# A change to a kernel

A Trainium2 kernel in raw Bass. Each change is traced through the code before it is run; then its result is given, and at the end why.

## The inputs

From the reference program:

~~~python
D_MODEL = 1024
BATCH = 1
SEQ = 512
DEPTH = 2
GRID_W = 64
CTX_LEN = 256
N_MIXERS = 2
EXPAND = 2
D_BRANCH = EXPAND * D_MODEL
FNET_GROUPS = 8
FNET_GROUP_DIM = D_BRANCH // FNET_GROUPS
RET_QK_DIM = 256
RET_HEADS = D_MODEL // RET_QK_DIM
RET_V_DIM = D_BRANCH // RET_HEADS
RET_CHUNK = 128
RET_IN_DIM = 2 * RET_HEADS * RET_QK_DIM + 2 * D_BRANCH
ROPE_BASE = 10000.0
EPS = 1e-6
N_FNET_LAYERS = (DEPTH + 1) // 2
N_RET_LAYERS = DEPTH // 2
kernel_name = 'hybrid_fnet_retention_dit_trunk'
_drawn_inputs = setup_inputs
def setup_inputs(seed: int = 0) -> dict:
    key = jax.random.key(seed)
    ks = jax.random.split(key, 16)
    f32 = jnp.float32
    nrm = lambda k, s: jax.random.normal(k, s, f32)
    return {
        'x': nrm(ks[0], (BATCH, SEQ, D_MODEL)),
        'c': nrm(ks[1], (BATCH, D_MODEL)),
        'ctx': nrm(ks[2], (BATCH, CTX_LEN, D_MODEL)),
        'c_ctx': nrm(ks[3], (D_MODEL,)),
        'norm_g': 1.0 + 0.02 * nrm(ks[4], (DEPTH, D_MODEL)),
        'ada_w': nrm(ks[5], (DEPTH, D_MODEL, 3 * D_MODEL)) * (0.5 * D_MODEL ** -0.5),
        'ada_b': 0.01 * nrm(ks[6], (DEPTH, 3 * D_MODEL)),
        'fnet_w_in': nrm(ks[7], (N_FNET_LAYERS, D_MODEL, 2 * D_BRANCH)) * D_MODEL ** -0.5,
        'fnet_w_out': nrm(ks[8], (N_FNET_LAYERS, D_BRANCH, D_MODEL)) * D_BRANCH ** -0.5,
        'ret_w_in': nrm(ks[9], (N_RET_LAYERS, D_MODEL, RET_IN_DIM)) * D_MODEL ** -0.5,
        'ret_w_out': nrm(ks[10], (N_RET_LAYERS, D_BRANCH, D_MODEL)) * D_BRANCH ** -0.5,
        'ret_decay': (-5.0 - jnp.arange(RET_HEADS, dtype=f32))[None, None, :]
                     + 0.1 * nrm(ks[11], (N_RET_LAYERS, 2, RET_HEADS)),
        'final_g': 1.0 + 0.02 * nrm(ks[12], (D_MODEL,)),
    }
def setup_inputs(seed=0):
    import zlib
    import numpy as np
    out = dict(_drawn_inputs(seed))
    spreads = {}
    factors = {'norm_g': 6.865, 'ada_b': 4.977, 'final_g': 2.888}
    for name, (base, spread) in spreads.items():
        noise = np.random.default_rng([zlib.crc32(name.encode()), seed]).standard_normal(out[name].shape)
        drawn = base * np.exp(spread * noise) if base else spread * noise
        out[name] = __import__('jax').numpy.asarray(drawn.astype(out[name].dtype))
    for name, factor in factors.items():
        out[name] = (out[name] * factor).astype(out[name].dtype)
    return out
~~~

## The kernel

This version passes the check below. Parts that the changes do not touch are left out, as marked.

~~~python
from contextlib import ExitStack
import numpy as np
import concourse.bass as bass
from concourse import mybir
F32 = mybir.dt.float32
F32R = mybir.dt.float32r
I32 = mybir.dt.int32
ALU = mybir.AluOpType
ACT = mybir.ActivationFunctionType
P = 128
D = 1024
KT = D // P
LAT, CTX = 512, 256
TOK = LAT + CTX
TT = TOK // P
DB = 2048
FT = DB // P
GROUPS, GDIM = 8, 256
HEADS, QK, DV = 4, 256, 512
GRID_W = 64
ROPE_BASE = 10000.0
EPS = 1e-6
HALF = LAT // 2 + 1
# ... lines 24 to 34 stand in the diff
HEAD_PER = 12
SLOT_OUT1 = SLOT_HEAD + HEAD_PER * HEADS
SLOTS = SLOT_OUT1 + 2 * KT
RAW_BUFS = 3
CHUNKS = 4 + GROUPS
V_BANK = (0, 2, 3, 4, 5, 1)
POOL_TILES = 3
DONE0 = 4
# ... lines 43 to 53 stand in the diff
    buf = (n + first) % bufs
    return buf, 16 * (before[buf] + n // bufs + 1)
def raw_step(phase, per_iteration):
    return 16 * (per_iteration // PHASES[phase][1])
def dft_tables():
    p = np.arange(P)[:, None, None]
    def phase(tiles, cols, n):
# ... lines 61 to 68 stand in the diff
    ctx = np.concatenate([np.cos(phase(2, np.arange(CHALF), CTX)),
# ... lines 70 to 75 stand in the diff
    pos = np.arange(LAT)
    ang = np.concatenate([freqs[:, None] * (pos // GRID_W)[None, :].astype(np.float32),
                          freqs[:, None] * (pos % GRID_W)[None, :].astype(np.float32)], 0)
# ... lines 79 to 87 stand in the diff
            return ctx.enter_context(nc.sbuf_tensor(name, shape, dt))
        def sem(name):
            return ctx.enter_context(nc.semaphore(name))
        ring = sb("ring", [P, 2, 2, SLOT], F32R)
# ... lines 92 to 95 left out
        xreg = sb("xreg", [P, 2 * KT * NF])
        gate = sb("gate", [P, FT * TOK])
        raw = sb("raw", [P, RAW_BUFS, SLOT])
# ... lines 99 to 104 left out
        ones = sb("ones", [P, P])
# ... lines 106 to 110 left out
        banks = ctx.enter_context(nc.psum_tensor("banks", [P, 8 * 512], F32))
        def bank(b, n=512, off=0, parts=P):
            return banks[0:parts, 512 * b + off:512 * b + off + n]
        def f32(ap):
            return ap.bitcast(F32)
        def one(ap, i):
            return ap[:, bass.ds(i, 1), :].rearrange("p a n -> p (a n)")
# ... lines 118 to 136 left out
        hf = [[hreg[:, (2 * part + kind) * KT * NF:(2 * part + kind + 1) * KT * NF].rearrange(
            "p (k n) -> p k n", k=KT) for kind in range(2)] for part in range(2)]
        ident = gate[:, TT * D:TT * D + P]
        diag = gate[:, TT * D + P:TT * D + P + TOK].rearrange("p (t n) -> p t n", t=TT)
        rstd0 = gate[:, TT * D + P + TOK:TT * D + P + 2 * TOK]
        y3 = xreg[:, :].rearrange("p (g n) -> p g n", g=GROUPS)
        tables = [wreg[:, TABLE_COLS * i:TABLE_COLS * (i + 1)] for i in range(2)]
        at = [0]
        def take(a, b):
            v = wreg[:, at[0]:at[0] + a * b].rearrange("p (a b) -> p a b", a=a)
            at[0] += a * b
# ... lines 148 to 165 stand in the diff
            o = (kk % 8) * 2 * TOK + part * TOK
            return r[:, o:o + TOK]
# ... lines 168 to 191 left out
        s_small, s_decay, s_feat = sem("small_in"), sem("decay_in"), sem("feat_in")
        s_tok = sem("token_tables_in")
        s_x = [sem(f"x_tokens_in{i}") for i in range(TT)]
        s_raw = [sem(f"raw_in{i}") for i in range(RAW_BUFS)]
        s_xt, s_rope, s_out = sem("x_columns_in"), sem("rope_in"), sem("out_stored")
        s_xl2, s_xc2 = sem("xl_again"), sem("xc_again")
        s_row = sem("nyq_row_in")
        ones_set, ident4_set, ident_set = sem("ones_set"), sem("ident4_set"), sem("ident_set")
        eps_set = sem("eps_set")
# ... lines 201 to 208 stand in the diff
        rows_done, rows_tr, mod_copied = sem("rows_done"), sem("rows_tr"), sem("mod_copied")
        turning = sem("turning")
        mods, shift_done = sem("mods_done"), sem("shift_done")
        hf_hi, hf_lo = sem("h_transform_hi"), sem("h_transform_lo")
# ... lines 213 to 220 stand in the diff
        scaled, sum_sq_done = sem("x_scaled"), sem("sum_sq_done")
# ... lines 222 to 240 left out
        def _(sp):
            def load(phase, n, t):
                bufs = PHASES[phase][1]
                buf = raw_at(phase, n)[0]
                sp.wait_ge(split_done, 2 * t + (2 - 2 * bufs + SPLIT0))
                sp.dma_start(raw[:, buf, :], stream[t]).then_inc(s_raw[buf], 16)
            sp.dma_start(small[:, :], small_in).then_inc(s_small, 16)
            sp.dma_start(dk[:, 0, :], decay_in.partition_broadcast(P)).then_inc(s_decay, 16)
            sp.dma_start(xreg[:, 0:FEAT_COLS], tables_in[:, 0:FEAT_COLS]).then_inc(s_feat, 16)
            for t in range(2):
                load("start", t, t)
            for t in range(TT):
                if t == 3:
# ... lines 254 to 264 stand in the diff
            with sp.Fori(0, KT) as j:
                for n in range(2):
                    load("out0", n, 2 * j + (SLOT_OUT0 + n))
# ... lines 268 to 273 left out
            for m in range(KT):
                if m < POOL_TILES:
                    sp.wait_ge(out_pool, m + 1)
                    src = tmp_t[:, m, 0:LAT]
                else:
                    sp.wait_ge(out_vec, m - POOL_TILES + 1)
                    src = x3[:, m, :]
                sp.dma_start(out[m], src).then_inc(s_out, 16)
            sp.wait_ge(s_out, 16 * KT)
        @block.gpsimd
        def _(pool):
# ... lines 285 to 329 left out
            pool.memset(ones[:, :], 1.0).then_inc(ones_set, 1)
            pool.memset(ident4[:, :], 0.0).then_inc(ident4_set, 1)
            pool.wait_ge(ident4_set, 1)
# ... lines 333 to 338 stand in the diff
            pool.wait_ge(s_tok, 16)
            for a, b in ((FEAT_COLS, FEAT_COLS + 4 * NB), (FEAT_COLS + 4 * NB, TABLE_COLS)):
                pool.tensor_copy(tables[0][:, a:b], xreg[:, a:b]).then_inc(tab_hi, 1)
            pool.wait_ge(xs_lo, TT)
            pool.dma_start(tmp_t[:, :, 0:LAT],
# ... lines 344 to 360 stand in the diff
            for k in range(KT):
                pool.tensor_tensor(tmp_t[:, k, :], tmp_t[:, k, :], rstd0, ALU.mult).then_inc(x_normed, 1)
                pool.wait_ge(x_normed, k + 1)
# ... lines 364 to 371 stand in the diff
                    pool.wait_ge(z_done, 4 * p + (2 * half + 2 + 8))
                    if half:
                        pool.wait_ge(gated, 8 * p + 4)
                        for i in range(2):
                            pool.dma_start(y3[0:1, p, NF * i:NF * i + NF],
                                           nyq_p[p:p + 1, :]).then_inc(s_row, 16)
# ... lines 378 to 421 left out
            def head(h, first):
# ... lines 423 to 444 left out
        def _(act):
            def hi(phase, n, t, i=0, per=0):
                buf, landed = raw_at(phase, n)
                act.wait_ge(s_raw[buf], raw_step(phase, per) * i + landed if per else landed)
                for a in range(2):
# ... lines 450 to 459 stand in the diff
            act.activation(tables[0][:, 0:FEAT_COLS], xreg[:, 0:FEAT_COLS],
                           ACT.Copy).then_inc(tab_hi, 1)
            hi("start", 0, 0)
            hi("start", 1, 1)
            def x_root(t):
# ... lines 465 to 470 left out
                act.activation(tok_rstd[:, t:t + 1], tok_ss[:, t:t + 1], ACT.Sqrt, scale=1.0 / D,
                               bias=eps[:, :]).then_inc(tok_root, 1)
# ... lines 473 to 488 stand in the diff
                for dst, src, n in ((NF, 0, HALF - 2), (HALF, LAT // 2, CHALF),
                                    (NF + HALF - 2, LAT // 2 + CHALF, CHALF - 2)):
# ... lines 491 to 500 stand in the diff
            for k in range(KT):
# ... lines 502 to 529 stand in the diff
            def g_hi(kk):
                act.wait_ge(gated, 8 * (kk // 2) + 8)
                act.activation(g0(kk, 0), gate0[:, kk, :], ACT.Copy).then_inc(ghi, 1)
            def gates(jj, q, split=None, last=False):
                j = 2 * jj + q
                for n in range(2, Z_PER + 2):
                    if last and n >= Z_PER:
                        hi("out0", n - Z_PER, SLOT_OUT0 + n - Z_PER)
                    else:
                        hi("z", Z_PER * q + n, Z_PER * j + (SLOT_Z + n), jj, 2 * Z_PER)
                for half in range(2):
                    for a, b, src in ((0, LAT, bank(3 * q + half)),
                                      (LAT, TOK, bank(3 * q + 2, CTX, CTX * half))):
                        act.activation(one(gate0[:, :, a:b], 2 * j + half), src,
                                       ACT.Silu).then_inc(z_done, 1)
                if split is not None:
                    act.wait_ge(gated, 8 * split + 8)
                    for half in range(2):
# ... lines 548 to 553 stand in the diff
                gates(jj, 1, 2 * jj - 1)
            gates(3, 0)
            gates(3, 1, last=True)
# ... lines 557 to 564 left out
            def x1_tile(m, q):
                for v, (a, b, x) in enumerate(((0, LAT, x3), (LAT, TOK, xc3))):
                    act.wait_ge(x1_done, 2 * m + (v + 1 + 4))
                    act.wait_ge(acc_done, 2 * m + (v + 1))
                    act.activation(sq_t[:, q, a:b], one(x, m), ACT.Square).then_inc(sq_done, 1)
                    act.activation(one(tmp_t[:, :, a:b], m), one(x, m), ACT.Copy,
                                   scale=one(amul[:, 1, :, v:v + 1], m)).then_inc(scaled, 1)
# ... lines 572 to 621 left out
            def head(h, first=False, last=False):
# ... lines 623 to 715 left out
        def _(dve):
# ... lines 717 to 721 left out
            def lo(phase, n, t):
                buf = raw_at(phase, n)[0]
                for a in range(2):
                    c = slice(a * SLOT // 2, (a + 1) * SLOT // 2)
# ... lines 726 to 736 stand in the diff
                                  ALU.subtract).then_inc(tab_lo, 1)
            def copy_rows(c, used):
                dve.wait_ge(slot_done, 2 * used + (2 + DONE0))
                dve.wait_ge(rows_tr, c + 1)
                dve.tensor_copy(rows, bank(7, parts=4)).then_inc(rows_done, 1)
            def copy_mod(c):
                dve.wait_ge(rows_tr, c + 2)
                dve.tensor_copy(mod_t[:, bass.ds(4 * c, 4), :],
                                bank(6, 16).rearrange("p (t r) -> p t r", t=4)).then_inc(mod_copied, 1)
# ... lines 746 to 755 left out
            dve.sem_inc(split_done, SPLIT0)
            dve.sem_inc(rows_tr, 1)
            dve.sem_inc(ds_done, 2)
            dve.sem_inc(x1_done, 4)
            dve.sem_inc(acc_done, 3)
            dve.memset(eps[:, :], EPS).then_inc(eps_set, 1)
            dve.wait_ge(csf_done, 1)
            for v in range(2):
                c = csf[:, KT * v:KT * v + KT]
                link(dve.tensor_copy(cond[:, :, 2 * v], c))
                dve.tensor_tensor(cond[:, :, 2 * v + 1], c, f32(cond[:, :, 2 * v]),
                                  ALU.subtract).then_inc(cond_done, 1)
            table_lo(1, 0, FEAT_COLS)
            lo("start", 0, 0)
            lo("start", 1, 1)
            def x_rstd(t):
                dve.wait_ge(tok_root, t + 1)
# ... lines 773 to 780 stand in the diff
                dve.wait_ge(tok_rstd_done, t + 1)
# ... lines 782 to 787 left out
                dve.scalar_tensor_tensor(out=xs[1][:, t, :], in0=x_tok[:, t, :],
                                         scalar=tok_rstd[:, t:t + 1], in1=f32(xs[0][:, t, :]),
                                         op0=ALU.mult, op1=ALU.subtract).then_inc(xs_lo, 1)
                if t == 3:
# ... lines 792 to 799 stand in the diff
                dve.wait_ge(dft_done, k + 1)
                dve.tensor_copy(xf[:, k, 0:HALF], bank(2 * (k % 2), HALF)).then_inc(cosine_out, 1)
# ... lines 802 to 815 stand in the diff
            dve.wait_ge(sine_out, 3 * KT)
# ... lines 817 to 823 left out
            dve.tensor_tensor(hf[1][0][:, :, ends], shift0, f32(hf[0][0][:, :, ends]),
                              ALU.subtract).then_inc(shift_done, 1)
# ... lines 826 to 830 left out
            for k in range(KT):
                for v, kind, a, src, size in TRANSFORM_PARTS:
                    n += 1
                    dve.wait_ge(hf_hi, n)
                    dve.scalar_tensor_tensor(out=hf[1][kind][:, k, a:a + size],
                                             in0=xf[:, k, src:src + size],
# ... lines 837 to 866 stand in the diff
                                  ALU.subtract).then_inc(hlo_done, 1)
            def gates(jj, q, split=None, first=False, last=False):
                j = 2 * jj + q
                for n in range(2, Z_PER + 2):
                    if last and n >= Z_PER:
                        lo("out0", n - Z_PER, SLOT_OUT0 + n - Z_PER)
                    else:
                        lo("z", Z_PER * q + n, Z_PER * j + (SLOT_Z + n))
                    if n == Z_PER:
                        copy_rows(j + 4, Z_PER * j + (SLOT_Z + Z_PER - 1))
                if not first:
                    copy_mod(j + 3)
                if split is not None:
                    for half in range(2):
                        kk = 2 * split + half
                        dve.wait_ge(ghi, kk + 1)
# ... lines 883 to 888 stand in the diff
                gates(jj, 1, 2 * jj - 1)
            gates(3, 0)
            gates(3, 1, last=True)
            def g_lo(kk):
                dve.wait_ge(ghi, kk + 1)
                dve.tensor_tensor(g0(kk, 1), gate0[:, kk, :], f32(g0(kk, 0)),
                                  ALU.subtract).then_inc(glo, 1)
# ... lines 896 to 900 left out
            dve.wait_ge(mod_copied, CHUNKS + 1)
# ... lines 902 to 993 left out
            def head(h, first=False, last=False):
# ... lines 995 to 1132 left out
        def _(pe):
            def mm3(out, left, right, start, stop):
                pe.matmul(out, left[0], right[0], start=start, stop=False)
                pe.matmul(out, left[0], right[1], start=False, stop=False)
                return pe.matmul(out, left[1], right[0], start=False, stop=stop)
            def split(t, half):
                pe.wait_ge(split_done, 2 * t + (half + 1 + SPLIT0))
            def part_of(par, col, n=P):
                return tuple(ring[:, par, part, col:col + n] for part in range(2))
# ... lines 1142 to 1152 left out
            def project_pair(t, chunks, ready=None, between=None, shared=False, middle=None):
                for k in range(KT):
# ... lines 1155 to 1158 left out
                    if ready is not None:
                        pe.wait_ge(hlo_done, ready + k + 1)
# ... lines 1161 to 1165 left out
                    if k % 2:
                        last.then_inc(slot_done, 1)
                    if k == KT // 2 and between is not None:
# ... lines 1169 to 1187 stand in the diff
                    k = 2 * q + half
                    if k == 0:
# ... lines 1190 to 1194 left out
                    last.then_inc(slot_done, 1)
            def turn_rows(c):
                pe.wait_ge(rows_done, c + 2)
                pe.wait_ge(mod_copied, c + 1)
                pe.sem_inc(turning, 1)
                for i in range(4):
                    last = pe.transpose(bank(6, 4, 4 * i), rows[:, P * i:P * i + P], ident4[:, :])
                last.then_inc(rows_tr, 1)
# ... lines 1203 to 1210 stand in the diff
            for k in range(KT):
                if k >= 2:
# ... lines 1213 to 1217 left out
                for out, table, t0, n in ((bank(b, NB), lat_cos, 0, 4),
                                          (bank(b + 1, LAT // 2), lat_sin, 0, 4),
                                          (bank(b + 1, CTX, LAT // 2), ctx_tab, 4, 2)):
                    for t in range(n):
                        if k == 0:
                            pe.wait_ge(xs_lo, t0 + t + 1)
                        last = mm3(out, x_part(t0 + t), (table[0][:, t, :], table[1][:, t, :]),
                                   t == 0, t == n - 1)
# ... lines 1226 to 1268 stand in the diff
                pe.wait_ge(z_done, 4 * j + 4)
                lat, ctx_out = (3 * q, 3 * q + 1), 3 * q + 2
                def adaln_half():
                    if not first:
                        turn_rows(j + 3)
                    ada_slot(j + 4, 0, t + 1, 1)
                    ada_slot(j + 4, 1, t + 2, 0)
                project_pair(t, [both_chunks(bank(lat[i]), bank(ctx_out, CTX, CTX * i))
# ... lines 1277 to 1286 stand in the diff
                gates(jj, 1)
            def out_pair(t, chunks, g, ready, between=None, shared=False):
                for kk in range(FT):
                    if kk % 2 == 0:
                        split(t + kk // 4, kk // 2 % 2)
                    pe.wait_ge(glo, ready + kk + 1)
# ... lines 1293 to 1298 left out
                    if kk % 2:
                        last.then_inc(slot_done, 1)
# ... lines 1301 to 1331 left out
            def head(h, first=False):
# ... lines 1333 to 1409 left out
            pe.matmul(bank(0), ones[:, :], acc_t[:, 0:LAT], start=True, stop=True).then_inc(sum_sq_done, 1)
# ... lines 1411 to 1415 left out
def pairs(w, rows, cols):
    part = w[rows][:, cols]
    return [part[4 * P * i:4 * P * (i + 1)].reshape(4, P, 2 * P).transpose(1, 0, 2).reshape(P, SLOT)
            for i in range(len(rows) // (4 * P))]
def weight_stream(ada_w, fnet_in, fnet_out, ret_in, ret_out):
    i = np.arange(P)
    all_rows = np.arange(D)
# ... lines 1423 to 1437 stand in the diff
        slots += gates[0:1] + rows[0:2] + gates[1:2] + rows[2:4]
    order = np.concatenate(feats)
# ... lines 1440 to 1462 left out
def kernel(x, c, ctx, c_ctx, norm_g, ada_w, ada_b, fnet_w_in, fnet_w_out, ret_w_in, ret_w_out,
# ... lines 1464 to 1471 left out
    arrays = {
# ... lines 1473 to 1475 left out
        "small_in": np.concatenate([columns(c[0]), columns(c_ctx), columns(norm_g[0]),
                                    columns(norm_g[1]), columns(final_g), columns(ada_b[0]),
                                    columns(ada_b[1])], 1),
# ... lines 1479 to 1484 stand in the diff
    nc = bacc.Bacc("TRN2", target_bir_lowering=False, num_devices=1)
    args = [nc.dram_tensor(n, a.shape, F32, kind="ExternalInput").ap() for n, a in arrays.items()]
    out = nc.dram_tensor("out", (KT, P, LAT), F32, kind="ExternalOutput").ap()
# ... lines 1488 to 1490 left out
~~~

## The check

Each version is built for the chip and then run in the instruction-level simulator with its race detector on. The run must end, and the outputs must be finite and agree with the reference within bounds. A version can fail by a data race, a semaphore race, a deadlock, NaN or inf, wrong values, a read of memory that it has not written, or a refusal by the build. The simulator fills memory that was never written with NaN and refuses most reads of bytes that still belong to an earlier tile. The race detector takes semaphore waits and drains, with what follows from them, as order. Queue order serves between TensorE's matmuls and transposes, except in the row-tile case below; on another engine it does not order a compute instruction's write after an earlier compute instruction's read, whatever the distance. It also counts as data races, when nothing orders them, two engines on one PSUM bank and 32-partition quadrant, reads included; two matmuls from different row tiles of one tiling mode into one bank and quadrant; and two Pool instructions in which different Q7 cores both read or both write the same 16 partitions, the cores being counted from each operand's start partition. A wait on an engine's compute instruction covers its earlier compute instructions. Most reads of SBUF or PSUM bytes last written under another tensor's name are refused, padding included.

## Change 1, to the kernel above

~~~diff
--- before.py
+++ after.py
@@ -24,11 +24,11 @@
 CHALF = CTX // 2 + 1
 NF = HALF + CHALF
 NB = HALF + 1
-WCOLS = GDIM + 2
+FEAT_COLS = 2 * P + P + GROUPS
 SLOT = 1024
-SLOT_ADA0 = 2
+SLOT_ADA0 = 0
 SLOT_U = SLOT_ADA0 + 16
-SLOT_Z = SLOT_U + 2 * (GROUPS - 1)
+SLOT_Z = SLOT_U + 2 * GROUPS
 Z_PER = 6
 SLOT_OUT0 = SLOT_Z + Z_PER * GROUPS
 SLOT_HEAD = SLOT_OUT0 + 2 * KT
@@ -43,11 +43,11 @@
 SPLIT0 = 6
 PHASES = {
     "start": (0, 3, 0, (0, 0, 0)),
-    "u": (SLOT_U, 2, 0, (6, 6, 6)),
-    "z": (SLOT_Z, 3, 2, (13, 13, 6)),
-    "out0": (SLOT_OUT0, 2, 0, (29, 29, 22)),
-    "head": (SLOT_HEAD, 3, 2, (37, 37, 22)),
-    "out1": (SLOT_OUT1, 2, 0, (53, 53, 38)),
+    "u": (SLOT_U, 3, 1, (6, 5, 5)),
+    "z": (SLOT_Z, 3, 2, (11, 11, 10)),
+    "out0": (SLOT_OUT0, 2, 0, (27, 27, 26)),
+    "head": (SLOT_HEAD, 3, 2, (35, 35, 26)),
+    "out1": (SLOT_OUT1, 2, 0, (51, 51, 42)),
 }
 def raw_at(phase, n):
     _, bufs, first, before = PHASES[phase]
@@ -61,8 +61,9 @@
         rows = p + P * np.arange(tiles)[None, :, None]
         return 2 * np.pi * ((rows * np.asarray(cols)[None, None, :]) % n) / n
     k = np.arange(P)
-    feat = np.concatenate([np.cos(phase(2, k, GDIM)), np.sin(phase(2, k, GDIM)),
-                           np.cos(phase(2, [P], GDIM)), np.zeros((P, 2, 1))], 2) / np.sqrt(GDIM)
+    sign = np.cos(np.pi * k)[:, None]
+    feat = np.concatenate([np.cos(phase(1, k, GDIM))[:, 0], np.sin(phase(1, k, GDIM))[:, 0],
+                           np.zeros((P, GROUPS - 1)), sign, np.zeros((P, P))], 1) / np.sqrt(GDIM)
     lat_cos = np.cos(phase(4, np.arange(NB), LAT)) / np.sqrt(LAT)
     lat_sin = np.concatenate([np.sin(phase(4, np.arange(1, HALF - 1), LAT)),
                               np.zeros((P, 4, 1))], 2) / np.sqrt(LAT)
@@ -70,6 +71,10 @@
                           np.sin(phase(2, np.arange(1, CHALF - 1), CTX))], 2) / np.sqrt(CTX)
     return np.ascontiguousarray(np.concatenate(
         [t.reshape(P, -1) for t in (feat, lat_cos, lat_sin, ctx)], 1).astype(np.float32))
+def middle_table():
+    sign = np.cos(np.pi * np.arange(P))[None, None, :]
+    rows = np.eye(GROUPS)[:, :, None] * sign / np.sqrt(GDIM)
+    return np.ascontiguousarray(rows.reshape(GROUPS, GROUPS * P).astype(np.float32))
 def rope_tables():
     nf = QK // 4
     freqs = ROPE_BASE ** (-np.arange(nf, dtype=np.float32) / np.float32(nf))
@@ -79,9 +84,9 @@
     return np.ascontiguousarray(np.concatenate([np.cos(ang), np.sin(ang)], 1).astype(np.float32))
 TRANSFORM_PARTS = ((0, 0, 1, 1, HALF - 1), (1, 0, HALF + 1, HALF + 1, CHALF - 1),
                    (0, 1, 1, NF, HALF - 2), (1, 1, HALF + 1, NF + HALF - 2, CHALF - 2))
-FEAT_COLS = 2 * WCOLS
 TABLE_COLS = FEAT_COLS + 4 * NB + 4 * (LAT // 2) + 2 * CTX
-def build(nc, x_lat, x_ctx, x_rows, small_in, decay_in, stream, tables_in, rope_in, out):
+def build(nc, x_lat, x_ctx, x_rows, small_in, decay_in, stream, tables_in, middle_in, middle_w_in,
+          rope_in, out):
     ctx = ExitStack()
     with ctx:
         def sb(name, shape, dt=F32):
@@ -148,18 +153,23 @@
             return v
         feat, lat_cos, lat_sin, ctx_tab = [], [], [], []
         for _ in range(2):
-            feat.append(take(2, WCOLS))
+            feat.append(take(1, FEAT_COLS)[:, 0, :])
             lat_cos.append(take(4, NB))
             lat_sin.append(take(4, LAT // 2))
             ctx_tab.append(take(2, CTX))
         assert at[0] == 2 * TABLE_COLS
-        wf = [take(KT, WCOLS), take(KT, WCOLS)]
-        nyq_w = [take(KT, GROUPS), take(KT, GROUPS)]
+        u_s = [[take(2, NF), take(2, NF)] for _ in range(2)]
+        mid_w = [take(KT, GROUPS), take(KT, GROUPS)]
+        mid_rows = take(GROUPS, P)
+        mid_s = [take(1, NF)[:, 0, :], take(1, NF)[:, 0, :]]
         assert at[0] <= WREG
+        mid_rows_f = xreg[:, 4096:4096 + GROUPS * P].rearrange("p (g n) -> p g n", g=GROUPS)
+        mid_w_f = xreg[:, 5120:5120 + KT * GROUPS].rearrange("p (k g) -> p k g", k=KT)
         rows = dist[0:4, 0:512]
         nyq_p = dist[0:GROUPS, 512:512 + NF]
         tok_ss, tok_rstd = dist[:, TOK:TOK + TT], dist[:, TOK + 8:TOK + 8 + TT]
         shift0 = dist[:, TOK + 16:TOK + 32].rearrange("p (k v) -> p k v", v=2)
+        fold = gate[:, 9232:9232 + 2 * SLOT].rearrange("p (b n) -> p b n", b=2)
         q_f = gate[:, TT * D + P + 2 * TOK:TT * D + P + 2 * TOK + NF]
         def g0(kk, part):
             r = wreg if kk < 8 else hreg
@@ -201,8 +211,11 @@
         hi_done, split_done, slot_done = sem("hi_done"), sem("split_done"), sem("slot_done")
         csf_done, cond_done = sem("csf_done"), sem("cond_done")
         tab_hi, tab_lo = sem("table_hi_done"), sem("table_lo_done")
-        wf_mm, wf_hi, wf_lo = sem("wf_mm_done"), sem("wf_hi_done"), sem("wf_lo_done")
-        nyq_copied = sem("nyq_copied")
+        s_mid, mid_zero = sem("middle_in"), sem("middle_zeroed")
+        mid_hi, mid_lo, mid_mm = sem("middle_w_hi"), sem("middle_w_lo"), sem("middle_mm")
+        mid_s_hi, mid_s_lo = sem("middle_s_hi"), sem("middle_s_lo")
+        sum_done, diff_done = sem("fold_sum_done"), sem("fold_diff_done")
+        u_hi_done, u_lo_done, f_done = sem("u_hi_done"), sem("u_lo_done"), sem("features_done")
         tok_sq, tok_root, tok_rstd_done = sem("tok_sq_done"), sem("tok_root_done"), sem("tok_rstd")
         xs_hi, xs_hi_act, xs_lo = sem("x_hi_done"), sem("x_hi_by_scalar"), sem("x_lo_done")
         dft_done, sine_out, cosine_out = sem("dft_done"), sem("sine_out"), sem("cosine_out")
@@ -213,8 +226,8 @@
         diag_done, rstd_row_mm, rstd_row = sem("diag_done"), sem("rstd_row_mm"), sem("rstd_row")
         x_normed, h_made = sem("x_normed"), sem("h_made")
         hhi_done, hlo_done = sem("h_hi_done"), sem("h_lo_done")
-        u_done, q_copied, ds_done = sem("u_done"), sem("q_copied"), sem("ds_done")
-        nyq_mm, nyq_vec = sem("nyq_mm"), sem("nyq_vec")
+        q_copied, ds_done = sem("q_copied"), sem("ds_done")
+        nyq_vec = sem("nyq_vec")
         z_done, gated = sem("z_done"), sem("gated")
         ghi, glo = sem("g_hi_done"), sem("g_lo_done")
         x1_done, sq_done, acc_done = sem("x1_done"), sem("sq_done"), sem("acc_done")
@@ -254,11 +267,14 @@
                     sp.dma_start(xreg[:, FEAT_COLS:TABLE_COLS],
                                  tables_in[:, FEAT_COLS:TABLE_COLS]).then_inc(s_tok, 16)
                 sp.dma_start(x_tok[:, t, :], x_rows[t]).then_inc(s_x[t], 16)
+            sp.wait_ge(mid_zero, 3)
+            sp.dma_start(mid_rows_f[0:GROUPS, :, :],
+                         middle_in.rearrange("r (g n) -> r g n", g=GROUPS)).then_inc(s_mid, 16)
+            sp.dma_start(mid_w_f, middle_w_in.rearrange("p (k g) -> p k g", k=KT)).then_inc(s_mid, 16)
             for t in range(2, SLOT_U):
                 load("start", t, t)
-            with sp.Fori(0, GROUPS - 1) as j:
-                for n in range(2):
-                    load("u", n, 2 * j + (SLOT_U + n))
+            for n in range(2 * GROUPS):
+                load("u", n, SLOT_U + n)
             with sp.Fori(0, GROUPS) as j:
                 for n in range(Z_PER):
                     load("z", n, Z_PER * j + (SLOT_Z + n))
@@ -333,6 +349,9 @@
             pool.affine_select(out=ident4[:, :], in_=ident4[:, :], compare_op=ALU.not_equal,
                                fill=1.0, base=0, pattern=[[-1, 4]],
                                channel_multiplier=1).then_inc(ident4_set, 1)
+            pool.memset(mid_rows_f, 0.0).then_inc(mid_zero, 1)
+            for part in range(2):
+                pool.memset(f32(mid_s[part]), 0.0).then_inc(mid_zero, 1)
             pool.wait_ge(s_decay, 16)
             decay_first()
             pool.wait_ge(tab_hi, 1)
@@ -344,17 +363,22 @@
                            x_lat.rearrange("p (k t) -> p k t", k=KT)).then_inc(s_xt, 16)
             pool.dma_start(tmp_t[:, :, LAT:TOK],
                            x_ctx.rearrange("p (k t) -> p k t", k=KT)).then_inc(s_xt, 16)
-            def nyquist_weights(g):
-                pool.wait_ge(wf_lo, KT * g + KT)
-                for part in range(2):
-                    pool.tensor_copy(nyq_w[part][:, :, g:g + 1],
-                                     f32(wf[part][:, :, GDIM:GDIM + 1])).then_inc(nyq_copied, 1)
-            nyquist_weights(0)
+            def fold_sum(n):
+                buf, landed = raw_at("u", n)
+                pool.wait_ge(s_raw[buf], landed)
+                if n >= 2:
+                    pool.wait_ge(split_done, 2 * (SLOT_U + n - 2) + 1 + SPLIT0)
+                pool.tensor_tensor(fold[:, n % 2, 0:512], raw[:, buf, 0:512], raw[:, buf, 512:1024],
+                                   ALU.add).then_inc(sum_done, 1)
+            fold_sum(0)
+            fold_sum(1)
             pool.wait_ge(hf_lo, KT + 1)
             pool.memset(ident, 0.0).then_inc(ident_set, 1)
             pool.wait_ge(ident_set, 1)
             pool.affine_select(out=ident, in_=ident, compare_op=ALU.not_equal, fill=1.0, base=0,
                                pattern=[[-1, P]], channel_multiplier=1).then_inc(ident_set, 1)
+            fold_sum(2)
+            fold_sum(3)
             decay_second()
             pool.wait_ge(s_xt, 32)
             pool.wait_ge(rstd_row, 1)
@@ -364,8 +388,9 @@
                 for v, (a, b) in enumerate(((0, LAT), (LAT, TOK))):
                     pool.tensor_scalar(tmp_t[:, k, a:b], tmp_t[:, k, a:b], amul[:, 0, k, v:v + 1],
                                        mod0[:, k, v:v + 1], ALU.mult, ALU.add).then_inc(h_made, 1)
-                if k < KT - 1:
-                    nyquist_weights(k + 1)
+                if 2 * k + 5 < 2 * GROUPS:
+                    fold_sum(2 * k + 4)
+                    fold_sum(2 * k + 5)
             pool.wait_ge(nyq_vec, 1)
             def gate_group(p):
                 for half in range(2):
@@ -450,10 +475,13 @@
                     c = slice(a * SLOT // 2, (a + 1) * SLOT // 2)
                     act.wait_ge(slot_done, 2 * t + (a + 1 - 4 + DONE0))
                     act.activation(ring[:, n % 2, 0, c], raw[:, buf, c], ACT.Copy).then_inc(hi_done, 1)
-            def wf_hi_tiles(g, s):
-                for r in range(4 * s, 4 * s + 4):
-                    act.wait_ge(wf_mm, KT * g + r + 1)
-                    act.activation(wf[0][:, r, :], bank(4 + r % 4, WCOLS), ACT.Copy).then_inc(wf_hi, 1)
+            def fold_hi(n):
+                t = SLOT_U + n
+                for a in range(2):
+                    c = slice(a * SLOT // 2, (a + 1) * SLOT // 2)
+                    act.wait_ge((sum_done, diff_done)[a], n + 1)
+                    act.wait_ge(slot_done, 2 * t + (a + 1 - 4 + DONE0))
+                    act.activation(ring[:, n % 2, 0, c], fold[:, n % 2, c], ACT.Copy).then_inc(hi_done, 1)
             act.wait_ge(s_small, 16)
             act.activation(csf[:, :], small[:, 0:16], ACT.Silu).then_inc(csf_done, 1)
             act.wait_ge(s_feat, 16)
@@ -473,16 +501,15 @@
             act.wait_ge(eps_set, 1)
             x_root(0)
             x_root(1)
-            wf_hi_tiles(0, 0)
-            wf_hi_tiles(0, 1)
             for t in range(2, TT):
                 x_root(t)
                 if t > 3:
                     act.wait_ge(tok_rstd_done, t)
                     act.activation(xs[0][:, t - 1, :], x_tok[:, t - 1, :], ACT.Copy,
                                    scale=tok_rstd[:, t - 1:t]).then_inc(xs_hi_act, 1)
-            hi("start", 2, 2)
-            hi("start", 3, 3)
+            act.wait_ge(s_mid, 32)
+            act.activation(mid_rows, mid_rows_f, ACT.Copy).then_inc(mid_hi, 1)
+            act.activation(mid_w[0], mid_w_f, ACT.Copy).then_inc(mid_hi, 1)
             for k in range(KT):
                 act.wait_ge(dft_done, k + 1)
                 b = bank(2 * (k % 2) + 1)
@@ -491,10 +518,10 @@
                     act.activation(xf[:, k, dst:dst + n], b[:, src:src + n],
                                    ACT.Copy).then_inc(sine_out, 1)
                 if k < KT - 1:
-                    hi("start", 2 * k + 4, 2 * k + 4)
-                    hi("start", 2 * k + 5, 2 * k + 5)
-            hi("u", 0, SLOT_U)
-            hi("u", 1, SLOT_U + 1)
+                    hi("start", 2 * k + 2, 2 * k + 2)
+                    hi("start", 2 * k + 3, 2 * k + 3)
+            fold_hi(0)
+            fold_hi(1)
             act.wait_ge(mods, 1)
             act.wait_ge(cosine_out, KT)
             act.wait_ge(sine_out, 3 * KT)
@@ -502,28 +529,40 @@
                 for v, kind, a, src, n in TRANSFORM_PARTS:
                     act.activation(hf[0][kind][:, k, a:a + n], xf[:, k, src:src + n], ACT.Copy,
                                    scale=amul[:, 0, k, v:v + 1]).then_inc(hf_hi, 1)
+            def u_hi(g):
+                act.wait_ge(slot_done, 2 * (SLOT_U + 2 * g + 1) + 2 + DONE0)
+                if g >= 2:
+                    act.wait_ge(f_done, g - 1)
+                for kind in range(2):
+                    act.activation(u_s[g % 2][0][:, kind, :], bank(2 * (g % 2) + kind, NF),
+                                   ACT.Copy).then_inc(u_hi_done, 1)
             def copy_q(g):
-                act.wait_ge(u_done, g + 1)
+                act.wait_ge(f_done, g + 1)
                 act.wait_ge(ds_done, 2 * g + 2)
-                act.activation(q_f, bank(1, NF), ACT.Copy).then_inc(q_copied, 1)
+                act.activation(q_f, bank(5, NF), ACT.Copy).then_inc(q_copied, 1)
             act.sem_inc(z_done, 8)
             act.wait_ge(rest_done, 1)
             act.activation(dk[:, 7, :], dk[:, 7, :], ACT.Ln).then_inc(ln_done, 1)
-            def u_group(g, n, phase, i=0, per=0):
-                copy_q(g)
-                act.wait_ge(nyq_copied, 2 * g + 2)
-                wf_hi_tiles(g + 1, 0)
-                hi(phase, n, 2 * g + (SLOT_U + 2), i, per)
-                wf_hi_tiles(g + 1, 1)
-                hi(phase, n + 1, 2 * g + (SLOT_U + 3), i, per)
-            u_group(0, 2, "u")
-            act.wait_ge(rstd_row_mm, 1)
-            act.activation(rstd0, banks[:, 2 * 512:2 * 512 + TOK], ACT.Copy).then_inc(rstd_row, 1)
-            with act.Fori(1, GROUPS - 2) as g:
-                u_group(g, 2, "u", g, 2)
-            u_group(GROUPS - 2, 0, "z")
-            copy_q(GROUPS - 1)
-            act.wait_ge(nyq_mm, 1)
+            for g in range(GROUPS):
+                if g >= 1:
+                    u_hi(g - 1)
+                if g >= 2:
+                    copy_q(g - 2)
+                if g < GROUPS - 1:
+                    fold_hi(2 * g + 2)
+                    fold_hi(2 * g + 3)
+                else:
+                    hi("z", 0, SLOT_Z)
+                    hi("z", 1, SLOT_Z + 1)
+                if g == 0:
+                    act.wait_ge(mid_mm, 1)
+                    act.activation(mid_s[0][0:GROUPS, :], bank(7, NF, parts=GROUPS),
+                                   ACT.Copy).then_inc(mid_s_hi, 1)
+                    act.wait_ge(rstd_row_mm, 1)
+                    act.activation(rstd0, banks[:, 4 * 512:4 * 512 + TOK], ACT.Copy).then_inc(rstd_row, 1)
+            u_hi(GROUPS - 1)
+            copy_q(GROUPS - 2)
+            act.wait_ge(slot_done, 2 * SLOT_Z + DONE0)
             for k in range(KT):
                 act.wait_ge(h_made, 2 * k + 2)
                 act.activation(h_hi[:, k, :], tmp_t[:, k, :], ACT.Copy).then_inc(hhi_done, 1)
@@ -548,6 +587,7 @@
                         act.activation(g0_hi_at(2 * split + half), one(gate0, 2 * split + half),
                                        ACT.Copy).then_inc(ghi, 1)
             gates(0, 0)
+            copy_q(GROUPS - 1)
             gates(0, 1)
             with act.Fori(1, 3) as jj:
                 gates(jj, 0, 2 * jj - 2)
@@ -726,11 +766,20 @@
                     dve.wait_ge(hi_done, 2 * t + (a + 1))
                     dve.tensor_tensor(ring[:, n % 2, 1, c], raw[:, buf, c],
                                       f32(ring[:, n % 2, 0, c]), ALU.subtract).then_inc(split_done, 1)
-            def wf_lo_tiles(g, s):
-                for r in range(4 * s, 4 * s + 4):
-                    dve.wait_ge(wf_hi, KT * g + r + 1)
-                    dve.tensor_tensor(wf[1][:, r, :], bank(4 + r % 4, WCOLS), f32(wf[0][:, r, :]),
-                                      ALU.subtract).then_inc(wf_lo, 1)
+            def fold_diff(n):
+                buf, landed = raw_at("u", n)
+                dve.wait_ge(s_raw[buf], landed)
+                if n >= 2:
+                    dve.wait_ge(split_done, 2 * (SLOT_U + n - 2) + 2 + SPLIT0)
+                dve.tensor_tensor(fold[:, n % 2, 512:1024], raw[:, buf, 0:512], raw[:, buf, 512:1024],
+                                  ALU.subtract).then_inc(diff_done, 1)
+            def fold_lo(n):
+                t = SLOT_U + n
+                for a in range(2):
+                    c = slice(a * SLOT // 2, (a + 1) * SLOT // 2)
+                    dve.wait_ge(hi_done, 2 * t + (a + 1))
+                    dve.tensor_tensor(ring[:, n % 2, 1, c], fold[:, n % 2, c],
+                                      f32(ring[:, n % 2, 0, c]), ALU.subtract).then_inc(split_done, 1)
             def table_lo(n, a, b):
                 dve.wait_ge(tab_hi, n)
                 dve.tensor_tensor(tables[1][:, a:b], xreg[:, a:b], f32(tables[0][:, a:b]),
@@ -773,8 +822,6 @@
                 dve.reciprocal(tok_rstd[:, t:t + 1], tok_rstd[:, t:t + 1]).then_inc(tok_rstd_done, 1)
             x_rstd(0)
             x_rstd(1)
-            wf_lo_tiles(0, 0)
-            wf_lo_tiles(0, 1)
             for t in range(TT):
                 if 1 <= t < TT - 1:
                     x_rstd(t + 1)
@@ -792,8 +839,8 @@
                     table_lo(2, FEAT_COLS, FEAT_COLS + 4 * NB)
                 if t == 4:
                     table_lo(3, FEAT_COLS + 4 * NB, TABLE_COLS)
-            lo("start", 2, 2)
-            lo("start", 3, 3)
+            dve.wait_ge(mid_hi, 2)
+            dve.tensor_tensor(mid_w[1], mid_w_f, f32(mid_w[0]), ALU.subtract).then_inc(mid_lo, 1)
             dve.wait_ge(rest_done, 1)
             dve.reciprocal(dk[:, 4, :], dk[:, 4, :]).then_inc(rest_done, 1)
             for k in range(KT):
@@ -802,14 +849,18 @@
                 if k % 2 == 0 and k > 0:
                     copy_mod(k // 2 - 1)
                 if k < KT - 1:
-                    lo("start", 2 * k + 4, 2 * k + 4)
-                    lo("start", 2 * k + 5, 2 * k + 5)
+                    lo("start", 2 * k + 2, 2 * k + 2)
+                    lo("start", 2 * k + 3, 2 * k + 3)
                 if k % 2:
-                    copy_rows(k // 2, 2 * k + 3)
+                    copy_rows(k // 2, SLOT_ADA0 + 2 * k + 1)
+            fold_diff(0)
+            fold_diff(1)
             copy_mod(3)
             dve.wait_ge(mod_copied, 5)
             columns(mod0[:, :, :], 0, 16, ((0, 16, bias0[:, 0:16]),))
             multiplier(0, mod0[:, 8:16, :])
+            fold_lo(0)
+            fold_lo(1)
             ends = slice(0, HALF + 1, HALF)
             dve.wait_ge(mods, 1)
             dve.wait_ge(cosine_out, KT)
@@ -837,30 +888,41 @@
                                              scalar=amul[:, 0, k, v:v + 1],
                                              in1=f32(hf[0][kind][:, k, a:a + size]), op0=ALU.mult,
                                              op1=ALU.subtract).then_inc(hf_lo, 1)
-            lo("u", 0, SLOT_U)
-            lo("u", 1, SLOT_U + 1)
+            def u_lo(g):
+                for kind in range(2):
+                    dve.wait_ge(u_hi_done, 2 * g + kind + 1)
+                    dve.tensor_tensor(u_s[g % 2][1][:, kind, :], bank(2 * (g % 2) + kind, NF),
+                                      f32(u_s[g % 2][0][:, kind, :]),
+                                      ALU.subtract).then_inc(u_lo_done, 1)
             def sum_diff(g):
                 dve.wait_ge(q_copied, g + 1)
                 for i, op in enumerate((ALU.subtract, ALU.add)):
-                    dve.tensor_tensor(one(y3[:, :, NF * i:NF * i + NF], g), bank(0, NF), q_f,
+                    dve.tensor_tensor(y3[:, g, NF * i:NF * i + NF], bank(4, NF), q_f,
                                       op).then_inc(ds_done, 1)
-            def u_group(g, n, phase):
-                sum_diff(g)
-                wf_lo_tiles(g + 1, 0)
-                lo(phase, n, 2 * g + (SLOT_U + 2))
-                wf_lo_tiles(g + 1, 1)
-                lo(phase, n + 1, 2 * g + (SLOT_U + 3))
             dve.wait_ge(ident_set, 2)
             for t in range(TT):
                 dve.tensor_scalar(diag[:, t, :], ident, tok_rstd[:, t:t + 1], None,
                                   ALU.mult).then_inc(diag_done, 1)
-            u_group(0, 0, "u")
-            with dve.Fori(1, GROUPS - 2) as g:
-                u_group(g, 0, "u")
-            u_group(GROUPS - 2, 0, "z")
-            sum_diff(GROUPS - 1)
-            dve.wait_ge(nyq_mm, 1)
-            dve.tensor_copy(nyq_p, bank(2, NF, parts=GROUPS)).then_inc(nyq_vec, 1)
+            for g in range(GROUPS):
+                if g < GROUPS - 1:
+                    fold_diff(2 * g + 2)
+                    fold_diff(2 * g + 3)
+                if g >= 1:
+                    u_lo(g - 1)
+                if g >= 2:
+                    sum_diff(g - 2)
+                if g < GROUPS - 1:
+                    fold_lo(2 * g + 2)
+                    fold_lo(2 * g + 3)
+                else:
+                    lo("z", 0, SLOT_Z)
+                    lo("z", 1, SLOT_Z + 1)
+                if g == 0:
+                    dve.wait_ge(mid_s_hi, 1)
+                    dve.tensor_tensor(mid_s[1][0:GROUPS, :], bank(7, NF, parts=GROUPS),
+                                      f32(mid_s[0][0:GROUPS, :]), ALU.subtract).then_inc(mid_s_lo, 1)
+            u_lo(GROUPS - 1)
+            sum_diff(GROUPS - 2)
             for k in range(KT):
                 dve.wait_ge(hhi_done, k + 1)
                 dve.tensor_tensor(h_lo[:, k, :], tmp_t[:, k, :], f32(h_hi[:, k, :]),
@@ -883,6 +945,9 @@
                         dve.tensor_tensor(g0_lo_at(kk), one(gate0, kk), f32(g0_hi_at(kk)),
                                           ALU.subtract).then_inc(glo, 1)
             gates(0, 0, first=True)
+            sum_diff(GROUPS - 1)
+            dve.wait_ge(f_done, GROUPS)
+            dve.tensor_copy(nyq_p, bank(6, NF, parts=GROUPS)).then_inc(nyq_vec, 1)
             gates(0, 1)
             with dve.Fori(1, 3) as jj:
                 gates(jj, 0, 2 * jj - 2)
@@ -1169,19 +1234,6 @@
                         between()
             def both_chunks(lat, ctx_out):
                 return (0, LAT, lat), (LAT, TOK, ctx_out)
-            def transform_weights(g, t):
-                for r in range(KT):
-                    if r % 4 == 0:
-                        split(t + r // 4, 0)
-                        split(t + r // 4, 1)
-                    if r >= 4:
-                        pe.wait_ge(wf_lo, KT * g + (r - 3))
-                    for d in range(2):
-                        last = mm3(bank(4 + r % 4, WCOLS), part_of(r // 4, 512 * d + P * (r % 4)),
-                                   (feat[0][:, d, :], feat[1][:, d, :]), d == 0, d == 1)
-                    last.then_inc(wf_mm, 1)
-                    if r % 4 == 3:
-                        pe.sem_inc(slot_done, 2)
             def ada_slot(c, q, t, par):
                 for half in range(2):
                     split(t, half)
@@ -1203,8 +1255,6 @@
             pe.sem_inc(slot_done, DONE0)
             pe.sem_inc(rows_done, 1)
             pe.sem_inc(mod_copied, 1)
-            pe.wait_ge(tab_lo, 1)
-            transform_weights(0, 0)
             pe.wait_ge(tab_lo, 3)
             pe.wait_ge(cond_done, 2)
             pe.wait_ge(ident4_set, 2)
@@ -1226,43 +1276,67 @@
                 last.then_inc(dft_done, 1)
                 if k % 2 == 0 and k > 0:
                     turn_rows(k // 2 - 1)
-                if k == 0:
-                    pe.wait_ge(wf_lo, KT)
                 for q in range(2):
                     ada_slot(k // 2, 2 * (k % 2) + q, SLOT_ADA0 + 2 * k + q, q)
             turn_rows(3)
-            def fourier(g, first=False):
+            def project_u(g):
+                if g >= 2:
+                    pe.wait_ge(u_lo_done, 2 * g - 2)
+                for s in range(2):
+                    for kind in range(2):
+                        split(SLOT_U + 2 * g + s, kind)
+                        for k in range(4 * s, 4 * s + 4):
+                            if g == 0:
+                                pe.wait_ge(hf_lo, 4 * k + 2 * kind + 2)
+                            last = mm3(bank(2 * (g % 2) + kind, NF),
+                                       part_of(s, 512 * kind + P * (k % 4)),
+                                       (hf[0][kind][:, k, :], hf[1][kind][:, k, :]),
+                                       k == 0, k == KT - 1)
+                        last.then_inc(slot_done, 1)
+            def middle_columns():
+                pe.wait_ge(mid_lo, 1)
+                for k in range(KT):
+                    last = mm3(bank(7, NF, parts=GROUPS), (mid_w[0][:, k, :], mid_w[1][:, k, :]),
+                               (hf[0][0][:, k, :], hf[1][0][:, k, :]), k == 0, k == KT - 1)
+                last.then_inc(mid_mm, 1)
+            def features(g):
+                pe.wait_ge(u_lo_done, 2 * g + 2)
                 pe.wait_ge(ds_done, 2 * g + 2)
-                for k in range(KT):
-                    pe.wait_ge(wf_lo, KT * g + (k + 1))
-                    if first:
-                        pe.wait_ge(hf_lo, 4 * k + 4)
-                    for kind in range(2):
-                        last = mm3(bank(kind, NF), tuple(w[:, k, P * kind:P * kind + P] for w in wf),
-                                   (hf[0][kind][:, k, :], hf[1][kind][:, k, :]), k == 0, k == KT - 1)
-                last.then_inc(u_done, 1)
+                cos_u = u_s[g % 2][0][:, 0, :], u_s[g % 2][1][:, 0, :]
+                sin_u = u_s[g % 2][0][:, 1, :], u_s[g % 2][1][:, 1, :]
+                mm3(bank(4, NF), (feat[0][:, 0:P], feat[1][:, 0:P]), cos_u, True, False)
+                for part in range(2):
+                    pe.matmul(bank(4, NF), mid_rows[:, g, :], mid_s[part], start=False, stop=part == 1)
+                mm3(bank(5, NF), (feat[0][:, P:2 * P], feat[1][:, P:2 * P]), sin_u, True, True)
+                o = 2 * P + GROUPS - 1 - g
+                for part in range(2):
+                    last = pe.matmul(bank(6, NF), feat[0][:, o:o + P], cos_u[part],
+                                     start=g == 0 and part == 0, stop=False)
+                if g == GROUPS - 1:
+                    for part in range(2):
+                        last = pe.matmul(bank(6, NF, parts=GROUPS), mid_rows[:, :, 0], mid_s[part],
+                                         start=False, stop=part == 1)
+                last.then_inc(f_done, 1)
             pe.wait_ge(shift_done, 5)
             pe.wait_ge(cosine_out, KT)
             pe.wait_ge(sine_out, 3 * KT)
-            fourier(0, first=True)
-            pe.wait_ge(mod_copied, 5)
-            transform_weights(1, SLOT_U)
+            project_u(0)
+            middle_columns()
             pe.wait_ge(ones_set, 1)
             pe.wait_ge(diag_done, TT)
             for t in range(TT):
-                last = pe.matmul(bank(2 + t // 4, P, P * (t % 4)), ones[:, :], diag[:, t, :],
+                last = pe.matmul(bank(4 + t // 4, P, P * (t % 4)), ones[:, :], diag[:, t, :],
                                  start=True, stop=True)
             last.then_inc(rstd_row_mm, 1)
-            with pe.Fori(1, GROUPS - 1) as g:
-                fourier(g)
-                transform_weights(g + 1, 2 * g + SLOT_U)
-            fourier(GROUPS - 1)
-            pe.wait_ge(nyq_copied, 2 * GROUPS)
+            project_u(1)
+            pe.wait_ge(mod_copied, 5)
+            pe.wait_ge(mid_s_lo, 1)
+            pe.wait_ge(mid_zero, 3)
             pe.wait_ge(rstd_row, 1)
-            for k in range(KT):
-                last = mm3(bank(2, NF, parts=GROUPS), (nyq_w[0][:, k, :], nyq_w[1][:, k, :]),
-                           (hf[0][0][:, k, :], hf[1][0][:, k, :]), k == 0, k == KT - 1)
-            last.then_inc(nyq_mm, 1)
+            for g in range(2, GROUPS):
+                features(g - 2)
+                project_u(g)
+            features(GROUPS - 2)
             def gates(jj, q, first=False, ready=None):
                 j = 2 * jj + q
                 t = Z_PER * j + SLOT_Z
@@ -1277,10 +1351,11 @@
                                  for i in range(2)], ready, shared=True, middle=adaln_half)
                 ada_slot(j + 4, 2, t + 4, 0)
                 ada_slot(j + 4, 3, t + 5, 1)
+            pe.wait_ge(u_lo_done, 2 * GROUPS)
+            gates(0, 0, first=True, ready=0)
+            features(GROUPS - 1)
             pe.wait_ge(ds_done, 2 * GROUPS + 2)
             pe.wait_ge(nyq_vec, 1)
-            gates(0, 0, first=True, ready=0)
-            pe.wait_ge(wf_lo, KT * GROUPS)
             gates(0, 1)
             with pe.Fori(1, 4) as jj:
                 gates(jj, 0)
@@ -1423,15 +1498,18 @@
     feats = [np.concatenate([GDIM * g + i, GDIM * g + np.where(i == 0, P, GDIM - i)])
              for g in range(GROUPS)]
     def group(g):
-        w = fnet_in[:, GDIM * g:GDIM * (g + 1)].T.reshape(2, P, 2, 512)
-        return [w[:, :, s, :].transpose(1, 0, 2).reshape(P, SLOT) for s in range(2)]
+        first = fnet_in[:, GDIM * g:GDIM * g + P]
+        mirrored = np.concatenate([np.zeros((D, 1), np.float32),
+                                   fnet_in[:, GDIM * g + P + 1:GDIM * (g + 1)][:, ::-1]], 1)
+        w = np.stack([first, mirrored]).reshape(2, 2, 4, P, P)
+        return [w[:, s].transpose(2, 0, 1, 3).reshape(P, SLOT) for s in range(2)]
     def ada(c):
         layer, first = c // 6, 512 * (c % 6)
         return [wide(ada_w[layer], first, k) for k in range(4)]
-    slots = group(0)
+    slots = []
     for c in range(4):
         slots += ada(c)
-    for g in range(1, GROUPS):
+    for g in range(GROUPS):
         slots += group(g)
     for g in range(GROUPS):
         gates, rows = pairs(fnet_in, all_rows, DB + feats[g]), ada(4 + g)
@@ -1479,6 +1557,8 @@
         "decay_in": ret_decay[0].reshape(8),
         "stream": weight_stream(ada_w, fnet_w_in[0], fnet_w_out[0], ret_w_in[0], ret_w_out[0]),
         "tables_in": dft_tables(),
+        "middle_in": middle_table(),
+        "middle_w_in": fnet_w_in[0][:, P:DB:GDIM].reshape(KT, P, GROUPS).transpose(1, 0, 2).reshape(P, -1),
         "rope_in": rope_tables(),
     }
     arrays = {n: np.ascontiguousarray(a) for n, a in arrays.items()}
~~~

### Trace

1. Hunks in order.
- Constants: `SLOT_ADA0 = 0`, `SLOT_U = 16`, `SLOT_Z = 32`, `FEAT_COLS = 392`, new `PHASES` counts.
- Tables: one 128-row cosine/sine block, 7 zero columns, a sign column, 128 zeros; `middle_table`.
- `wreg` views: `u_s`, `mid_w`, `mid_rows`, `mid_s` replace `wf`, `nyq_w`. `fold` in `gate`; `mid_rows_f`, `mid_w_f` in `xreg`.
- Semaphores: `s_mid`, `mid_*`, `sum_done`, `diff_done`, `u_hi_done`, `u_lo_done`, `f_done`.
- SP: middle DMAs, 16 unrolled u loads. Pool: memsets, `fold_sum`. Scalar: `fold_hi`, `u_hi`, moved `copy_q`. Vector: `fold_diff`, `fold_lo`, `u_lo`, late nyquist copy.
- PE: `project_u` (banks 0-3), `middle_columns` (7), `features` (4, 5, 6), row statistics in 4-5.
- Host: group packing, `middle_in`, `middle_w_in`.

2. Raw counts. Start slots 0..15 over three buffers give (6,5,5). u begins at buffer 1: n=0 waits 16*(5+0+1)=96; n=2 uses buffer 0 and waits 112; n=3 uses buffer 1 and waits 112. Sixteen u loads add (5,6,5), giving (11,11,10). n=15 is on buffer 1, so z starting at 2 fits. z adds 16 each: (27,27,26); out0 adds 8 to two: (35,35,26); head: (51,51,42). All match.

3. Can a u raw buffer be overwritten while Pool reads it? The load at t waits split_done 2t+2, covering slot t-3. `fold_lo` waits `hi_done`, and `fold_hi` waits `(sum_done, diff_done)[a]`. So a split implies both fold readers are done. The first z load (t=32, buffer 2) needs slot 29, which is u n=13 on buffer 2. Closed.

4. `fold` reuse. `fold_sum(2)` waits 2*16+1+6=39, the first-half split of slot 16; `fold_diff(2)` waits 40. The Vector write after its own earlier read therefore has an explicit wait. `fold` spans 9232..11279 of `gate`'s 12288 columns; `q_f` ends at 8194. gate0 reaches it at kk=12 (9216), in gates j=6, long afterwards. Other views in that stretch are among lines left out.

5. Space in `wreg`: 2*2960=5920; `u_s` 3088 makes 9008; `mid_w` 128 makes 9136; `mid_rows` 1024 makes 10160; `mid_s` 772 makes 10932. g0 for kk=7, part 1, needs 12288 columns of the same tensor, so the assertion on WREG should hold.

6. Staging in `xreg`. Tables end at 2960; the middle data is at 4096..5183, within 6176. Pool zeroes `mid_rows_f`, SP waits mid_zero 3, then DMAs 8 rows. Scalar waits s_mid 32, both DMAs in full. Could `xf`, if it shares `xreg`, overwrite these? Its definition is left out. With 768-column rows, row 5 reaches 4096. Vector writes cosine rows after `mid_hi` 2 and its own `mid_lo`. Scalar's rows 5 and 6 wait `dft_done`, behind PE's reuse of the bank pair; the exact k>=2 wait is left out. If it is on `cosine_out`, it covers both engines' middle reads.

7. DFT phase. ADA slots are 0..15. Scalar and Vector handle 0,1 first, then 2k+2, 2k+3 up to 15. `copy_rows(0, 3)` waits slot_done 2*3+2+4=12, exactly slots 0..3. The last, slot 15, waits 36. `turn_rows(3)` waits rows_done 5, so bank 7 is free for `middle_columns`.

8. `project_u(0)`. It waits hf_lo 4k+2*kind+2; parts are ordered kind 0, kind 0, kind 1, kind 1, so 4k+2 finishes kind 0 and 4k+4 kind 1. `split(16+s, kind)` selects the sum or difference half, and the columns `512*kind + P*(k%4)` match the packing (p, kind, r, c). Each kind accumulates in its own bank, so one `start` does not clear the other's bits. Four slot_done increments serve two slots.

9. Early order. `fold_hi(0)` waits slot_done 33 (slot 14, first half), reachable. Pool needs hf_lo 9 before `ident`; Vector produces it after `fold_lo(1)`. Scalar g=0 does `fold_hi(2)`, `fold_hi(3)`, then `mid_mm`, then `rstd_row_mm`. PE runs `project_u(0)`, `middle_columns`, diag, in that order. Pool's `fold_sum(4)` follows `rstd_row`, but nothing before that copy needs sum_done 5. No cycle.

10. Middle trip, g=2. Scalar `u_hi(1)` waits 2*19+2+4=44 = 4+2*20. `copy_q(0)` waits f_done 1; PE `features(0)` waits u_lo_done 2 (Vector at g=1), ds_done 2 (initial), and before the loop mid_s_lo and rstd_row. `project_u(2)` waits u_lo_done 2, freeing banks 0,1, and fold 4,5, split at g=1. `fold_hi(6)` then needs slot 20, released by `project_u(2)`. It advances.

11. Last trips. g=7: PE `features(5)` needs u_lo_done 12 and ds_done 12; both come at Vector g=6. `features(6)` needs 14 and 14, from Vector g=7. After the loops `u_hi(7)` waits 68, all u slots. `features(7)` needs u_lo_done 16 and ds_done 16; `sum_diff(6)` gives 2+14=16. Scalar's `copy_q(7)` and Vector's `sum_diff(7)` follow gates(0,0), as PE's `features(7)` does. Pool fold sums end at k=5 with 14 and 15, and its `nyq_vec` wait sits after all `h_made`, so h cannot be starved.

12. PSUM sharing. Scalar and Vector both read the u banks; `u_lo` waits u_hi_done 2g+kind+1. Bank 5 is read by `copy_q`, bank 4 by `sum_diff`; the next `features` waits ds_done. Bank 6: mod_copied 5 precedes the first start. It remains open across gates(0,0), which uses 0,1,2 and 7 and with `first=True` skips `turn_rows`. PE waits nyq_vec before gates(0,1), which transposes into 6. The Trainium skill's PSUM page says a `first_mm` clears only its own bank and quadrants, so the open sum survives.

13. h over hf. `h_hi` waits slot_done 2*32+4=68, after the last `project_u`; `middle_columns` came earlier. Its exact view is left out. `u_s` reuse waits f_done g-1. `nyq_p` overlaps `tok_rstd`; the f_done 8 wait implies PE's diag_done wait, ordering the Vector write after its diag reads. g0 writes into `wreg` follow Scalar's f_done 8.

14. Arithmetic. The mirrored column i is 256-i, zero at 0; sum pairs with cosine, difference with sine. The middle column contributes (-1)^k/16 through `mid_rows`. Sign column 263 viewed from o=263-g lands at output row g, and o+P is at most 391. The 1/16 values are exact, so omitting a low part loses nothing. The final 8-row matmul adds u[128]/16 per group; at feature 128 that sign is +1.

15. Zero rows. `mid_s` rows 8..127 come from Pool memsets through `f32(...)`; Scalar's write follows them through mid_zero and s_mid, and PE waits mid_zero 3. Would the build object to F32-written bytes read as F32R? The Trainium skill does not say; it remains a residual risk.

16. Weighing: every count traced agrees, and no certain fault appears. The riskiest new access is bank 6, held across gates(0,0); `pe.wait_ge(nyq_vec, 1)` and `first=True` keep the transposes out of it until Vector has copied the sum. The forecast is a pass, with doubt confined to views left out and the memset's type.

Verdict before the run: it passes the check (chance of passing: 82 in 100).

### Result

The version failed with a data race.

~~~text
RaceCondition: Single-core race (core 0)
WRITE(gate) without proper synchronization with prior op READ(gate) which is DVE instruction #112, but this WRITE is only synchronized with DVE instructions through #102.
Prior Instruction I-2955 : DVE TensorScalarPtr wait:S[h_transform_hi]>=19 out=[dt.float32r@hreg_set+10809:[[12352, 128], [1, 255]]] in=[dt.float32@gate_set+9602:[[12288, 128], [1, 255]], dt.float32@amul_set+8:[[32, 128], [1, 1]], dt.float32@hreg_set+4633:[[12352, 128], [1, 255]]] op0=AluOpType.mult reverse0=False op1=AluOpType.subtract reverse1=False apply_transpose=False is_tensor_scalar_addr=False is_scalar_tensor_tensor=True is_tensor_tensor_scan=False negate_second_output=False  update:S[h_transform_lo]++1
Current Instruction I-532 :  PL TensorTensor wait:S[split_done]>=39 out=[dt.float32@gate_set+9232:[[12288, 128], [1, 512]]] in=[dt.float32@raw_set:[[3072, 128], [1, 512]], dt.float32@raw_set+512:[[3072, 128], [1, 512]]] op=AluOpType.add  update:S[fold_sum_done]++1
~~~

## Why change 1 failed

Another version passed the same check. Against the failing version:

~~~diff
--- before.py
+++ after.py
@@ -163,13 +163,13 @@
         mid_rows = take(GROUPS, P)
         mid_s = [take(1, NF)[:, 0, :], take(1, NF)[:, 0, :]]
         assert at[0] <= WREG
-        mid_rows_f = xreg[:, 4096:4096 + GROUPS * P].rearrange("p (g n) -> p g n", g=GROUPS)
-        mid_w_f = xreg[:, 5120:5120 + KT * GROUPS].rearrange("p (k g) -> p k g", k=KT)
+        mid_rows_f = xreg[:, 2960:2960 + GROUPS * P].rearrange("p (g n) -> p g n", g=GROUPS)
+        mid_w_f = xreg[:, 3984:3984 + KT * GROUPS].rearrange("p (k g) -> p k g", k=KT)
         rows = dist[0:4, 0:512]
         nyq_p = dist[0:GROUPS, 512:512 + NF]
         tok_ss, tok_rstd = dist[:, TOK:TOK + TT], dist[:, TOK + 8:TOK + 8 + TT]
         shift0 = dist[:, TOK + 16:TOK + 32].rearrange("p (k v) -> p k v", v=2)
-        fold = gate[:, 9232:9232 + 2 * SLOT].rearrange("p (b n) -> p b n", b=2)
+        fold = xreg[:, 4128:4128 + 2 * SLOT].rearrange("p (b n) -> p b n", b=2)
         q_f = gate[:, TT * D + P + 2 * TOK:TT * D + P + 2 * TOK + NF]
         def g0(kk, part):
             r = wreg if kk < 8 else hreg
@@ -896,6 +896,8 @@
                                       ALU.subtract).then_inc(u_lo_done, 1)
             def sum_diff(g):
                 dve.wait_ge(q_copied, g + 1)
+                if g == 5:
+                    dve.wait_ge(split_done, 2 * SLOT_Z + SPLIT0)
                 for i, op in enumerate((ALU.subtract, ALU.add)):
                     dve.tensor_tensor(y3[:, g, NF * i:NF * i + NF], bank(4, NF), q_f,
                                       op).then_inc(ds_done, 1)
@@ -1308,14 +1310,14 @@
                 for part in range(2):
                     pe.matmul(bank(4, NF), mid_rows[:, g, :], mid_s[part], start=False, stop=part == 1)
                 mm3(bank(5, NF), (feat[0][:, P:2 * P], feat[1][:, P:2 * P]), sin_u, True, True)
+                if g == GROUPS - 1:
+                    for part in range(2):
+                        pe.matmul(bank(6, NF, parts=GROUPS), mid_rows[:, :, 0], mid_s[part],
+                                  start=False, stop=False)
                 o = 2 * P + GROUPS - 1 - g
                 for part in range(2):
                     last = pe.matmul(bank(6, NF), feat[0][:, o:o + P], cos_u[part],
-                                     start=g == 0 and part == 0, stop=False)
-                if g == GROUPS - 1:
-                    for part in range(2):
-                        last = pe.matmul(bank(6, NF, parts=GROUPS), mid_rows[:, :, 0], mid_s[part],
-                                         start=False, stop=part == 1)
+                                     start=g == 0 and part == 0, stop=g == GROUPS - 1 and part == 1)
                 last.then_inc(f_done, 1)
             pe.wait_ge(shift_done, 5)
             pe.wait_ge(cosine_out, KT)
~~~

`fold = gate[:, 9232:9232 + 2 * SLOT]` lies on live rows of `xf`. The message puts the Vector read at gate 9602 with 255 columns. `h_transform_hi` >= 19 means k=4, third part, src `NF` = 386, so row 4 starts at 9216. With 768-column rows, `xf` fills gate 6144..12287. `fold` (9232..11279) hits rows 4, 5 and 6.

The blamed write waits split_done 39, so it is `fold_sum(2)`. Pool's `pool.wait_ge(hf_lo, KT + 1)` covers only nine transforms. The read is the nineteenth, matching #102 against #112.

Worse, an ordered overwrite comes first: `fold_diff(0)`, `fold_diff(1)` and the sums that `fold_hi` awaits write `fold` before either engine's transform reads those rows. Correct waits alone would not save the values.

The rule, from the message: a write needs synchronisation with an earlier read on another engine. The overview page likewise calls unsynced concurrent access a real hazard. A chip would be harmed, since the code destroys `xf` on every schedule (not run).

The repair cures it. `fold` moves to xreg 4128..6175, with the middle staging moved to 2960..4047. As y3 group 5 spans 3860..4631, `sum_diff(5)` waits split_done 70, when all u slots are split.

The trace in hindsight. Step 4 went wrong. It checked `fold` against `q_f` and gate0 only, then set aside "Other views in that stretch". Step 6 asked whether `xf` might share `xreg`, and never asked the same of `gate`.

The printed code answers it. Pool waits `pool.wait_ge(hf_lo, KT + 1)` just before `pool.memset(ident, 0.0)`, and `ident` starts at gate `TT * D` = 6144. Vector signals `hf_lo` after reading `xf`, so that wait guards `xf` in gate. Eight rows of 768 columns fill exactly 6144..12287. The two fold sums before that wait, and `fold_diff(0)` before the transforms, then stand out.

Step 9 placed the hf_lo 9 wait and `fold_lo(1)` in order, yet used them only to look for a cycle. Step 16's "no certain fault" is false.

Step 15's doubt about the F32 memset is settled for this build and check: the passing version keeps `pool.memset(f32(mid_s[part]), 0.0)`. Its bank 6 reordering is not tied to this message.

To carry over. When a new buffer is carved from a shared tensor, find every view live there from the first new write on; an existing wait before a neighbouring view's first write shows which data still occupies the space.
